# A change to a kernel

A Trainium2 kernel in raw Bass. Each change is traced through the code before it is run; then its result is given, and at the end why.

## The inputs

From the reference program:

~~~python
D_MODEL = 1024
BATCH = 1
SEQ = 1024
DEPTH = 1
DEC_BATCH = 8
DEC_SEQ = 4
PAST_LEN = 8192
PAGE_SIZE = 128
HEAD_DIM = 64
N_HEADS = 8
D_ATTN = N_HEADS * HEAD_DIM
D_CONV = D_MODEL - D_ATTN
CONV_WIDTH = 3
WINDOWS = (128, 512, 2048)
DILATIONS = (1, 4, 16)
MAX_WINDOW = max(WINDOWS)
Q_BLOCK = 128
D_IN = 3 * D_ATTN + 3 * D_CONV
D_FF = -(-8 * D_MODEL // (3 * 256)) * 256
RMS_EPS = 1e-6
ATTN_SCALE = HEAD_DIM ** -0.5
NEG_INF = -1e30
kernel_name = "hymba_longnet_shortconv_step"
_drawn_inputs = setup_inputs
def setup_inputs(seed: int = 0) -> dict:
    key = jax.random.key(seed)
    ks = jax.random.split(key, 16)
    f32 = jnp.float32
    n_buf = min(MAX_WINDOW, PAST_LEN)
    def nrm(k, shape, scale):
        return jax.random.normal(k, shape, f32) * scale
    return {
        'x_prompt': nrm(ks[0], (BATCH, SEQ, D_MODEL), 1.0),
        'x_sample': nrm(ks[1], (DEC_BATCH, DEC_SEQ, D_MODEL), 1.0),
        'state_attn_k': nrm(ks[2], (DEPTH, DEC_BATCH, n_buf, N_HEADS, HEAD_DIM), 1.0),
        'state_attn_v': nrm(ks[3], (DEPTH, DEC_BATCH, n_buf, N_HEADS, HEAD_DIM), 1.0),
        'state_conv': nrm(ks[4], (DEPTH, DEC_BATCH, CONV_WIDTH - 1, D_CONV), 1.0),
        'norm_mix_g': 1.0 + nrm(ks[5], (DEPTH, D_MODEL), 0.01),
        'w_in': nrm(ks[6], (DEPTH, D_MODEL, D_IN), D_MODEL ** -0.5),
        'w_conv': nrm(ks[7], (DEPTH, CONV_WIDTH, D_CONV), CONV_WIDTH ** -0.5),
        'w_out': nrm(ks[8], (DEPTH, D_ATTN + D_CONV, D_MODEL), (D_ATTN + D_CONV) ** -0.5),
        'norm_ffn_g': 1.0 + nrm(ks[9], (DEPTH, D_MODEL), 0.01),
        'w_gate': nrm(ks[10], (DEPTH, D_MODEL, D_FF), D_MODEL ** -0.5),
        'w_up': nrm(ks[11], (DEPTH, D_MODEL, D_FF), D_MODEL ** -0.5),
        'w_down': nrm(ks[12], (DEPTH, D_FF, D_MODEL), D_FF ** -0.5),
        'norm_final_g': 1.0 + nrm(ks[13], (D_MODEL,), 0.01),
    }
def setup_inputs(seed=0):
    import zlib
    import numpy as np
    out = dict(_drawn_inputs(seed))
    spreads = {}
    factors = {'norm_mix_g': 3.827,
     'norm_ffn_g': 39.864,
     'norm_final_g': 30.028,
     'state_attn_k': 2.942,
     'state_attn_v': 3.572}
    for name, (base, spread) in spreads.items():
        noise = np.random.default_rng([zlib.crc32(name.encode()), seed]).standard_normal(out[name].shape)
        drawn = base * np.exp(spread * noise) if base else spread * noise
        out[name] = __import__('jax').numpy.asarray(drawn.astype(out[name].dtype))
    for name, factor in factors.items():
        out[name] = (out[name] * factor).astype(out[name].dtype)
    return out
~~~

## The kernel

This version passes the check below. Parts that the changes do not touch are left out, as marked.

~~~python
from contextlib import ExitStack
import numpy as np
import concourse.bass as bass
from concourse import mybir
F32 = mybir.dt.float32
F32R = mybir.dt.float32r
I32 = mybir.dt.int32
I16 = mybir.dt.int16
ALU = mybir.AluOpType
ACT = mybir.ActivationFunctionType
AX = mybir.AxisListType
P = 128
D = 1024
KT = D // P
PROMPT = 1024
NB, NT = 8, 4
SAMP = NB * NT
TOK = PROMPT + SAMP
NC = 3
CH = TOK // NC
HEADS, HD = 8, 64
DA = HEADS * HD
PAST = 2048
FF = 2816
EPS = 1e-6
LN2, LN3 = float(np.log(2.0)), float(np.log(3.0))
MASKED = -1e30
FT = FF // P
HK = FT // 2
HT = TOK // 2
QC = TOK // 4
SLOPE = [2.0 ** -(h + 1) for h in range(HEADS)]
FAR = 1536
KEYS = 4 * FAR // 16 + PAST - FAR
KBLK = KEYS // P
ROW = KEYS + SAMP
HALF = ROW // 2
QK_UNITS, V_UNITS, CONV_UNITS, OUT_UNITS = 8, 4, 12, 8
CONV0 = QK_UNITS + V_UNITS
OUT0 = CONV0 + CONV_UNITS
FFN0 = OUT0 + OUT_UNITS
RING = 3
# ... lines 43 to 49 stand in the diff
V_JOBS = 2 * VT
CONV_JOBS = CONV_UNITS * NC
IN_JOBS = QK_JOBS + V_JOBS + CONV_JOBS
def f32(ap):
    return ap.bitcast(F32)
def build(nc, xT, w, gains, taps, conv_state, state_k, state_v, yT, kT, v_out, conv_tail):
    with ExitStack() as ctx:
        def sb(name, shape, dt=F32):
            return ctx.enter_context(nc.sbuf_tensor(name, shape, dt))
        def sem(name):
            return ctx.enter_context(nc.semaphore(name))
        with nc.sbuf_tensor("qk_place", [P, KT * TOK], F32R) as qk_place:
            pass
        resid = sb("resid", [P, KT * TOK])
        res = resid[:, :].rearrange("p (k t) -> p k t", k=KT)
        ident = sb("ident", [P, P])
        ones = sb("ones", [P, P])
        g_sb = sb("g_sb", [P, 3, KT])
        r_last = sb("r_last", [P, 4, 3])
        r_half = sb("r_half", [P, 2, 6])
        with nc.sbuf_tensor("late", [P, 2, KT, TOK], F32) as late:
            pass
        with nc.sbuf_tensor("combo", [P, 2, 4, 4 * HT], F32R) as combo:
            pass
        act_hi = sb("act_hi", [P, KT, TOK], F32R)
        act_lo = sb("act_lo", [P, KT, TOK], F32R)
        with nc.sbuf_tensor("early", [P, 2, 4, TOK], F32) as early:
            pass
        with nc.sbuf_tensor("combo_b", [P, 2, 2, 4 * HT], F32R) as combo_b:
            pass
# ... lines 80 to 128 left out
        MOVING = {"P1": A11, "P2": A12, "P3": S4, "P4": A22, "P5": S1, "P6": S2, "P7": S3}
# ... lines 130 to 272 left out
        mean_sq, y_done, last_done = sem("mean_sq"), sem("y_done"), sem("last_done")
# ... lines 274 to 308 left out
        def half_unit(f, product):
            if f == 0:
                return raw("gate" if product == "G" else "up", f)
# ... lines 312 to 314 left out
            g, u = raw("gate", f), raw("up", f)
            first_t, second_t = weight_t(f)
            return {"P1": g[:, 0:512], "P2": g[:, 512:1024], "P6": second_t, "P7": u[:, 0:512], "P5": first_t,
                    "P4": g[:, 512:1024], "P3": u[:, 512:1024]}[product]
# ... lines 319 to 331 left out
        def first_gate_ready(eng, f):
            if f in PAIRED:
                eng.wait_ge(sub_put, sub_no(f - f % 2, "A", "p3") - (1 if f % 2 == 0 else 0))
            else:
                eng.wait_ge(gate1, GATED[f])
        def second_gate_ready(eng, f):
            if f in PAIRED:
                eng.wait_ge(sub_put, sub_no(f - f % 2, "B", "p3") - (1 if f % 2 == 0 else 0))
            else:
                eng.wait_ge(gate2, GATED[f])
# ... lines 342 to 374 left out
        def out_half(product, m):
            n, h = {"P1": (m, 0), "P2": (m, 0), "P6": (m, 1), "P4": (m, 1), "P5": (m + 4, 1), "P7": (m + 4, 1),
                    "P3": (m + 4, 0)}[product]
# ... lines 378 to 389 left out
        def _(sp):
# ... lines 391 to 422 left out
            def store_parts(j):
# ... lines 424 to 427 left out
                for x, part in enumerate((row_hi, row_lo)):
                    sp.dma_start(qk_d[n, x, :, tk], f32(part[j % OUT_RING][:, 0:m])).then_inc(rows_stored[j % OUT_RING], 16)
# ... lines 430 to 538 left out
            for product in ("P6", "P4"):
# ... lines 540 to 548 left out
            def load_raw(what, f):
                at, no = RAW_AT[what, f], RAW_NO[what, f]
                if no == 1 and at < STAGE:
                    sp.wait_ge(w_split, 2 * (FFN0 - STAGE + at) + 2)
                elif no > 1:
                    was, g = RAW_LOADS[at][no - 2]
                    for key in raw_used(was, g):
                        split_ready(sp, key)
                    if was == "gate" and g in PAIRS:
                        sp.wait_ge(pair_sum, pair_sums(g, "second", 3))
                sp.dma_start(raws[at], w[FFN0 + LOAD[what, f]]).then_inc(raw_in[at], 16)
            def store_hidden(h, f):
                sp.wait_ge((hidden1, hidden2)[h], f + 1)
                if f >= 2:
                    sp.wait_ge(h_out[h][f % 2], 16 * (f // 2))
                sp.dma_start(h_d[h, :, f, :].rearrange("p (x t) -> p x t", x=2), b2_of(f) if h else b1[f % 2]
                             ).then_inc(h_out[h][f % 2], 16)
            def put_away(k):
                sp.dma_start(res_d[:, k, :], res[:, k, :]).then_inc(scratch_out, 16)
            def load_hidden(name, piece):
                i, j = int(name[1]) - 1, int(name[2]) - 1
                k, n = 4 * piece, 3 if piece == 2 else 4
                f = HK * j + k
                sp.dma_start(place(HOME[name][k], n).rearrange("p (k t) -> p k t", k=n),
                             h_d[i, :, f:f + n, :]).then_inc(part_in_a[name][piece], 16)
            def load_down(n):
                s = STEP_ORDER[n]
                i, k = divmod(s, HK)
                if n >= DOWN_RAWS:
                    low_ready(sp, STEP_ORDER[n - DOWN_RAWS], 0)
                product = DOWN_PRODUCTS[i]
                if product in W_PLAIN:
                    x, y = W_PLAIN[product]
                    source = w[DOWN0 + HK * x + k][:, 512 * y:512 * y + 512]
                else:
                    source = t_d[k][:, 512 * W_SUMS[product]:512 * W_SUMS[product] + 512]
                sp.dma_start(down_words(s), source).then_inc(down_in[n % DOWN_RAWS], 16)
            for f in range(2):
                load_raw("gate", f)
                load_raw("up", f)
# ... lines 589 to 615 stand in the diff
                store_hidden(1, a - 1)
                load_raw(*(("gate", n) if n < PAIR_END else ("up", n)))
                load_raw(*(("up", n) if n < PAIR_END else ("gate", n)))
                if n < PAIR_END:
                    load_raw("gate", n + 1)
                load_raw("up", n + 1)
                store_hidden(0, a)
                store_hidden(1, a)
            store_hidden(0, PAIR_END - 1)
            store_hidden(1, PAIR_END - 1)
            load_raw("gate", FT - 1)
            sp.wait_ge(sub_done, SUBS * len(PAIRS))
            split_ready(sp, (PAIR_END - 2, "B4"))
            for k in range(KT):
                sp.dma_start(res[:, k, :], res_d[:, k, :]).then_inc(x_in[k], 16)
            store_hidden(0, FT - 2)
            store_hidden(1, FT - 2)
            sp.wait_ge(sums_added, 16 * 20)
            split_ready(sp, (FT - 2, "P3"))
            split_ready(sp, (FT - 2, "P7"))
            load_down(0)
            load_down(1)
            sp.wait_ge(gate_done, GATE_NO[FT - 1, "P1"])
            load_hidden("a11", 0)
            split_ready(sp, (FT - 1, "P5"))
            load_down(2)
            split_ready(sp, (FT - 1, "P6"))
            sp.wait_ge(t_made, T_BASE[FT - 1] + 4)
            load_down(3)
            split_ready(sp, (FT - 1, "P4"))
            load_down(4)
            load_down(5)
            split_ready(sp, (FT - 1, "P3"))
# ... lines 649 to 651 left out
            sp.wait_ge(gate_done, GATE_NO[FT - 1, "P2"])
            load_hidden("a11", 1)
            sp.wait_ge(gate_done, GATE_NO[FT - 1, "P6"])
# ... lines 655 to 662 left out
            store_hidden(0, FT - 1)
            store_hidden(1, FT - 1)
# ... lines 665 to 682 left out
        def _(pool):
# ... lines 684 to 736 left out
            def add_block(product, x, y, part):
                ks = slice(3 * part, min(3 * part + 3, HK))
# ... lines 739 to 785 left out
            def weight_low(f, product):
                pool.wait_ge(half_hi, HI_NO[f, product])
                cols_ = half_slots(f, product)
                pool.tensor_tensor(w_lo_row[:, cols_], half_unit(f, product), f32(w_hi_row[:, cols_]), ALU.subtract
                                   ).then_inc(half_split, 1)
            def down_lows(s):
                for x, (source, (hi, lo)) in enumerate(((down_words(s), down_weights(s)), (down_source(s), down_moving(s)))):
                    pool.wait_ge(down_high, 2 * AT[s] + x + 1)
                    pool.tensor_tensor(lo, source, f32(hi), ALU.subtract).then_inc(pool_low, 1)
            def weight_sums(f):
                g, u = raw("gate", f), raw("up", f)
                raw_ready(pool, "gate", f)
                raw_ready(pool, "up", f)
                if f == PAIR_END:
                    split_ready(pool, (f - 2, "P5"))
                    pool.wait_ge(pair_sum, pair_sums(f - 2, "second", 3))
                elif f > 1:
                    split_ready(pool, (f - 1, "P5"))
                    split_ready(pool, (f - 1, "P6"))
                    pool.wait_ge(t_made, T_BASE[f])
                pool.tensor_tensor(t1, u[:, 0:512], g[:, 0:512], ALU.subtract).then_inc(t_made, 1)
                pool.wait_ge(t_made, T_BASE[f] + 1)
                pool.tensor_tensor(t2, u[:, 512:1024], t1, ALU.subtract).then_inc(t_made, 1)
                pool.tensor_tensor(u[:, 0:512], u[:, 512:1024], u[:, 0:512], ALU.subtract).then_inc(t_made, 1)
            def last_weight_sum(f):
                g = raw("gate", f)
                split_ready(pool, (f, "P2"))
                pool.wait_ge(t_made, T_BASE[f] + 3)
                pool.tensor_tensor(g[:, 512:1024], g[:, 512:1024], t2, ALU.subtract).then_inc(t_made, 1)
            def second_hidden(f):
                pool.wait_ge(silu2, f + 1)
                pool.wait_ge(up2, f)
                pool.tensor_tensor(b2_of(f), b2_of(f), b3_of(f), ALU.mult).then_inc(hidden2, 1)
            def third_sum(f):
                u = raw("up", f)
                pool.wait_ge(pair_sum, pair_sums(f, "t", 0))
                pool.tensor_tensor(u[:, 0:512], u[:, 512:1024], u[:, 0:512], ALU.subtract).then_inc(t_made, 1)
            def pair_ahead(a):
                weight_low(a, "P1")
                weight_low(a + 1, "P1")
                weight_low(a, "A1")
                second_hidden(a - 2) if a > PAIR_FIRST else second_hidden(a - 1)
                third_sum(a)
                weight_low(a, "P6")
                weight_low(a, "A2")
                if a > PAIR_FIRST:
                    second_hidden(a - 1)
                third_sum(a + 1)
                weight_low(a + 1, "P6")
            pool.wait_ge(pv_done, STEPS // 2)
            straight(OUT0 + 3)
            straight(OUT0 + 4)
            straight(OUT0 + 5)
            pool.wait_ge(sums_copied, 64)
            add_block("P4", 1, 1, 0)
            straight(OUT0 + 6)
            add_block("P4", 1, 1, 1)
            straight(OUT0 + 7)
            add_block("P4", 1, 1, 2)
            add_block("P4", 1, 1, 3)
            weight_low(0, "G")
            weight_low(0, "U")
            weight_sums(1)
            weight_low(1, "P1")
            weight_low(1, "P2")
            last_weight_sum(1)
            weight_low(1, "P7")
            weight_low(2, "P1")
            weight_low(1, "P4")
            weight_low(1, "P6")
            weight_low(1, "P3")
            second_hidden(1)
            last_weight_sum(2)
# ... lines 859 to 873 stand in the diff
                for x, product in PAIR_ORDER[6:]:
                    weight_low(a + x, product)
                    if (x, product) == (0, "P7"):
                        if 0 <= part < 4:
                            add_block("P7", 1, 1, part)
                        elif part >= 4:
                            add_block("P6", 1, 1, part - 4)
                        if part == 0:
                            pool.wait_ge(sums_added, 16 * 9)
                    elif (x, product) == (1, "P5"):
                        if 0 <= part < 4:
                            add_block("P4", 1, 0, part)
                        elif part == 4:
                            add_block("P6", 1, 1, 3)
                if a + 2 < PAIR_END:
                    pair_ahead(a + 2)
            f = PAIR_END
            weight_low(f, "P1")
            weight_sums(f)
            weight_low(f, "P2")
            last_weight_sum(f)
            second_hidden(f - 2)
            weight_low(f, "P6")
            weight_low(f, "P7")
            second_hidden(f - 1)
            weight_low(f, "P5")
            weight_low(f, "P4")
            weight_low(f, "P3")
            weight_low(f + 1, "P1")
            weight_sums(f + 1)
            weight_low(f + 1, "P2")
            last_weight_sum(f + 1)
            for product in ("P6", "P7", "P5"):
                weight_low(f + 1, product)
            second_hidden(f)
            weight_low(f + 1, "P4")
            weight_low(f + 1, "P3")
            for step in range(POOL_STEPS - 1):
                down_lows(step)
            second_hidden(f + 1)
# ... lines 914 to 923 left out
        def _(pe):
# ... lines 925 to 1032 left out
            def scores(t):
# ... lines 1034 to 1046 left out
                for x, half in enumerate(sorted(score_halves(t))):
# ... lines 1048 to 1094 left out
            def out_job(j):
# ... lines 1096 to 1107 left out
                for i, k in enumerate((4, 5, 6, 7, 0, 1, 2, 3)):
# ... lines 1109 to 1208 left out
            def last_columns(q):
# ... lines 1210 to 1212 left out
                for i, o in enumerate(HALF_TILES):
# ... lines 1214 to 1221 left out
            def final_columns():
                pe.wait_ge(last_ss, 21)
                for i, o in enumerate(HALF_TILES):
# ... lines 1225 to 1227 left out
                for i, o in enumerate(HALF_TILES):
# ... lines 1229 to 1231 left out
            def last_rows(q):
# ... lines 1233 to 1235 left out
                for i, o in enumerate(HALF_TILES):
                    mm = pe.transpose(ps[:, ROW_BANK[q], o:o + P], wide[3 * (q % 2) + i], ident[:, :])
                mm.then_inc(last_spread, 1)
            def half_columns(h):
                pe.wait_ge(h_ss, HALF_END[h])
                for x in range(2):
                    for i, o in enumerate(HALF_TILES):
# ... lines 1243 to 1246 left out
            def half_rows(h):
                pe.wait_ge(half_broad, 6 * h + 6)
                for x in range(2):
                    for i, o in enumerate(HALF_TILES):
# ... lines 1251 to 1258 left out
            def plain_job(product):
                bank = {"G1": 6, "U1": 2, "G2": 0, "U2": 2}[product]
                split_ready(pe, (0, product[0]))
                if product == "G1":
                    pe.wait_ge(y_done, KT)
                elif product == "U1":
                    pe.wait_ge(h_done, OUT_JOBS)
                elif product == "G2":
                    pe.wait_ge(y_done, 2 * KT)
# ... lines 1268 to 1287 left out
            def gate_job(f, product):
                bank = {"P2": 4, "P4": 0, "P7": 0}.get(product, 6 if f % 2 else 2)
                split_ready(pe, (f, product))
                if product == "P1":
# ... lines 1292 to 1297 left out
                elif product == "P2":
# ... lines 1299 to 1301 left out
                    elif f == PAIR_END:
                        pe.wait_ge(sub_put, SUBS * len(PAIRS))
                    else:
                        pe.wait_ge(gate1, GATED[f - 1])
                elif product == "P7":
                    if f == 1:
                        pe.wait_ge(silu2, 1)
                    elif PAIR_FIRST < f <= PAIR_END:
                        pe.wait_ge(p7_kept, f - 1)
                        pe.wait_ge(u3_made, f - PAIR_FIRST)
                    else:
                        pe.wait_ge(gate2, GATED[f - 1])
                elif product == "P6":
# ... lines 1315 to 1317 left out
                elif product == "P3":
                    pe.wait_ge(up2, f)
                elif product == "P4":
# ... lines 1321 to 1324 left out
                first = product in ("P1", "P2", "P7")
# ... lines 1326 to 1335 left out
            def sub_jobs(a, name):
# ... lines 1337 to 1339 left out
                for i, p in enumerate(SUB_SLOTS[name[1]]):
# ... lines 1341 to 1358 left out
            def bank_free(i, m):
                if i:
                    pe.wait_ge(down_put, TILES[i] - 4 + m + 1)
                elif m == 0:
                    pe.wait_ge(gate2, GATED[FT - 1])
                elif m == 1:
                    pe.wait_ge(hidden1, FT - 1)
                elif m == 2:
                    pe.wait_ge(gate1, GATED[FT - 1])
# ... lines 1368 to 1404 left out
            for what in ORDER:
# ... lines 1406 to 1441 left out
            for i, o in enumerate(HALF_TILES):
# ... lines 1443 to 1445 left out
        def _(act):
# ... lines 1447 to 1451 left out
            def combo_high(which, y, k, made):
                act.wait_ge(y_done, made)
# ... lines 1454 to 1587 left out
            def keep_p1(f):
                act.wait_ge(gate_done, GATE_NO[f, "P1"])
                if f >= 2:
                    act.wait_ge(h_out[0][f % 2], 16 * (f // 2))
                copy(b1[f % 2], two_banks(bank_of(f))).then_inc(p1_kept, 1)
            def keep_u2(f):
                act.wait_ge(gate_done, GATE_NO[f, "P6"])
                if f not in PAIRED:
                    act.wait_ge(h_out[1][(f - 1) % 2], 16 * ((f - 1) // 2 + 1))
                elif f > PAIR_FIRST:
                    act.wait_ge(h_out[1][f % 2], 16 * (f // 2))
                copy(b2_of(f), two_banks(bank_of(f))).then_inc(u2_kept, 1)
            def keep_p7(f):
                act.wait_ge(gate_done, GATE_NO[f, "P7"])
                if f > 1:
                    act.wait_ge(hidden2, f - 1 if f in PAIRED else f)
                if f in PAIRED:
                    act.wait_ge(u3_made, f - PAIR_FIRST + 1)
                copy(b3_of(f), two_banks(0)).then_inc(p7_kept, 1)
            def silu_first(f):
                if f:
                    first_gate_ready(act, f)
                    act.activation(b1[f % 2], b1[f % 2], ACT.Silu).then_inc(silu1, 1)
                else:
                    act.wait_ge(gate_done, GATE_NO[0, "G1"])
                    act.wait_ge(half_spread, 2)
                    act.activation(b1[0], two_banks(6), ACT.Silu).then_inc(silu1, 1)
            def silu_second(f):
                if f:
                    second_gate_ready(act, f)
                    act.activation(b2_of(f), b2_of(f), ACT.Silu).then_inc(silu2, 1)
                else:
                    act.wait_ge(gate_done, GATE_NO[0, "G2"])
                    act.activation(b2, two_banks(0), ACT.Silu).then_inc(silu2, 1)
            def weight_high(f, product):
                free_slots(act, POS[f, product], 1 if f else 2)
                if product in ("G", "P1", "P2"):
                    raw_ready(act, "gate", f)
                elif product in ("U", "P3"):
                    raw_ready(act, "up", f)
                elif product == "A1":
                    raw_ready(act, "gate", f)
                elif product == "A4":
                    raw_ready(act, "gate", f + 1)
                elif product[0] in "AB":
                    group = "first" if product[0] == "A" else "second"
                    if product[1] in "23":
                        act.wait_ge(pair_sum, pair_sums(f, group, 2 if product[1] == "2" else 3))
                    else:
                        act.wait_ge(pair_sum, pair_sums(f + (product == "B4"), "fourth", 0))
                elif f in PAIRED and product == "P7":
                    act.wait_ge(t_made, THIRD_BASE + f - PAIR_FIRST + 1)
                elif f in PAIRED:
                    act.wait_ge(pair_sum, pair_sums(f, "t", ("P5", "P6").index(product)))
                else:
                    act.wait_ge(t_made, T_BASE[f] + ("P5", "P6", "P7", "P4").index(product) + 1)
                copy(w_hi_row[:, half_slots(f, product)], half_unit(f, product)).then_inc(half_hi, 1)
            def down_highs(s):
# ... lines 1646 to 1648 left out
                if s in EXTRA_NO:
                    if product == "P4":
# ... lines 1651 to 1658 left out
                if product in ("P1", "P2", "P4"):
# ... lines 1660 to 1691 left out
            weight_high(1, "P1")
            weight_high(1, "P2")
            silu_first(0)
# ... lines 1695 to 1699 left out
            keep_p1(1)
            weight_high(2, "P1")
            for k in range(4):
                combo_high(S3, s3_f, k, S3_AT[k])
            silu_second(0)
            weight_high(1, "P4")
            weight_high(1, "P6")
            for k in range(2):
                combo_high(S2, y11, k, S2_AT[k])
            keep_p7(1)
# ... lines 1710 to 1714 left out
            weight_high(2, "P2")
            weight_high(1, "P5")
            silu_first(1)
            act.wait_ge(dve_lo, 20)
            for k in range(2):
                combo_high(S4, y12, k, S4_AT[k])
            keep_u2(1)
            weight_high(2, "P7")
            weight_high(2, "P6")
            weight_high(1, "P3")
            for k in range(2, 4):
                combo_high(S4, y12, k, S4_AT[k])
            silu_second(1)
            keep_p1(2)
            weight_high(2, "P5")
            weight_high(2, "P4")
            weight_high(2, "P3")
            keep_u2(2)
            def block_high(group, n):
                act.wait_ge(act_sums, 8 * group + (3, 5, 6, 8)[n])
                which = ("s3", "s1", "s2", "s4")[n]
                copy(second[group][which][0], block_f[(2, 1, 0, 2)[n]]).then_inc(hi_done, 1)
            def next_high(a, n):
                if a < PAIR_END:
                    weight_high(a + PAIR_ORDER[n][0], PAIR_ORDER[n][1])
                else:
                    weight_high(a, PRODUCTS_AHEAD[n])
            silu_first(2)
            keep_p7(2)
            weight_high(3, "P1")
            weight_high(3, "P2")
            weight_high(3, "P6")
            weight_high(3, "P7")
# ... lines 1748 to 1781 stand in the diff
                weight_high(a + 1, "P7")
                silu_first(a)
# ... lines 1784 to 1791 stand in the diff
                weight_high(a, "B4")
                keep_p7(a + 1)
                weight_high(a + 1, "P3")
                next_high(a + 2, 0)
                next_high(a + 2, 1)
                silu_second(a)
                next_high(a + 2, 2)
# ... lines 1799 to 1805 stand in the diff
                silu_first(f)
                weight_high(f + 1, "P1")
                keep_u2(f)
                weight_high(f + 1, "P2")
                keep_p7(f)
                weight_high(f + 1, "P6")
                weight_high(f + 1, "P7")
                silu_second(f)
                weight_high(f + 1, "P5")
                weight_high(f + 1, "P4")
            keep_p1(FT - 1)
            weight_high(FT - 1, "P3")
            silu_first(FT - 1)
            keep_u2(FT - 1)
            down_highs(0)
            down_highs(1)
            keep_p7(FT - 1)
            down_highs(2)
            down_highs(3)
            silu_second(FT - 1)
            down_highs(4)
            down_highs(5)
            def late_square(h, m):
                act.wait_ge(down_put, (TILES[4] - 4, TILES[6] - 4)[h] + m + 1)
                if h == 0 and m == 0:
                    for i in range(2):
                        act.wait_ge(h_out[0][i], 16 * HK)
                        act.wait_ge(h_out[1][i], 16 * HK)
                if m == 3:
# ... lines 1835 to 1883 left out
        def _(dve):
# ... lines 1885 to 1939 left out
            def normal(out, k, kk, h):
                dve.wait_ge(half_spread, h + 1)
                dve.scalar_tensor_tensor(out[:, k, :].rearrange("p (x t) -> p x t", x=2),
                                         res[:, kk, half(h)].rearrange("p (x t) -> p x t", x=2), g_sb[:, 1, kk:kk + 1],
                                         two_banks(RSTD_BANK[h]), ALU.mult, ALU.mult).then_inc(y_done, 1)
            def combined(out, x, y, k, op, made):
                dve.wait_ge(y_done, made)
                dve.tensor_tensor(out[:, k, :], x[:, k, :], y[:, k, :], op).then_inc(y_done, 1)
# ... lines 1948 to 2262 left out
            def first_gate(f):
                dve.wait_ge(gate_done, GATE_NO[f, "P2"])
                dve.wait_ge(p1_kept, f)
                dve.tensor_tensor(b1[f % 2], two_banks(4), b1[f % 2], ALU.add).then_inc(gate1, 1)
            def second_up(f):
                dve.wait_ge(gate_done, GATE_NO[f, "P5"])
                dve.wait_ge(p7_kept, f)
                dve.tensor_tensor(b3_of(f), two_banks(6 if f % 2 else 2), b3_of(f), ALU.add).then_inc(up2, 1)
            def second_gate(f):
                dve.wait_ge(gate_done, GATE_NO[f, "P4"])
                dve.wait_ge(u2_kept, f)
                dve.tensor_tensor(b2, two_banks(0), b2, ALU.add).then_inc(gate2, 1)
            def first_hidden(f):
                dve.wait_ge(gate_done, GATE_NO[f, "P3" if f else "U1"])
                dve.wait_ge(silu1, f + 1)
                dve.tensor_tensor(b1[f % 2], two_banks(6 if f % 2 else 2), b1[f % 2], ALU.mult).then_inc(hidden1, 1)
# ... lines 2279 to 2287 left out
            def third_weight_sum():
                g, u = raw("gate", 2), raw("up", 2)
                raw_ready(dve, "gate", 2)
                raw_ready(dve, "up", 2)
                split_ready(dve, (1, "P5"))
                split_ready(dve, (1, "P6"))
                dve.wait_ge(t_made, 4)
                dve.tensor_tensor(t1, u[:, 0:512], g[:, 0:512], ALU.subtract).then_inc(t_made, 1)
            def third_weight_sums():
                u = raw("up", 2)
# ... lines 2298 to 2318 left out
            def pair_first_sum(f):
                g, u = raw("gate", f), raw("up", f)
                first_t = weight_t(f)[0]
                raw_ready(dve, "gate", f)
                raw_ready(dve, "up", f)
# ... lines 2324 to 2329 left out
            def pair_second_sum(f):
                u = raw("up", f)
# ... lines 2332 to 2362 left out
            def block_step(group, n):
                base = 8 * group
                (x11, x12), (x21, x22) = ([corner(group, kq, tq) for kq in range(2)] for tq in range(2))
                f0, f1, f2 = block_f
                def step(out, x, y, op, after=0):
                    if after:
                        dve.wait_ge(act_sums, base + after)
                    dve.tensor_tensor(out, x, y, op).then_inc(act_sums, 1)
                if n == 0:
                    if group == 0:
                        dve.wait_ge(scratch_out, 16 * KT)
                    dve.wait_ge(dve_lo, FIRST_PARTS + 4 * group)
                    step(f0, f32(x11[0]), f32(x11[1]), ALU.add)
                    step(f1, f32(x21[0]), f32(x21[1]), ALU.add)
                    step(f2, f0, f1, ALU.subtract, 2)
                elif n == 1:
                    block_low(group, 0)
                    dve.wait_ge(dve_lo, FIRST_PARTS + 4 * group + 1)
                    step(f2, f32(x22[0]), f32(x22[1]), ALU.add)
                    step(f1, f1, f2, ALU.add, 4)
                    step(f0, f1, f0, ALU.subtract, 5)
                elif n == 2:
                    block_low(group, 1)
                    step(f2, f32(x12[0]), f32(x12[1]), ALU.add)
                    block_low(group, 2)
                    step(f2, f2, f0, ALU.subtract, 7)
                else:
                    block_low(group, 3)
# ... lines 2391 to 2409 left out
            def down_lows(s):
                for x, (source, (hi, lo)) in enumerate(((down_words(s), down_weights(s)), (down_source(s), down_moving(s)))):
# ... lines 2412 to 2496 left out
            first_hidden(0)
# ... lines 2498 to 2505 left out
            first_gate(1)
            combined(y21, y21, y22, 0, ALU.add, Y22_AT[0])
            plain_hidden()
            combined(y21, y21, y22, 1, ALU.add, Y22_AT[1])
            combined(y11, y21, y11, 0, ALU.subtract, S1_AT[0])
            combined(y21, y21, y22, 2, ALU.add, Y22_AT[2])
            combined(y11, y21, y11, 1, ALU.subtract, S1_AT[1])
            combined(y21, y21, y22, 3, ALU.add, Y22_AT[3])
            combined(y11, y21, y11, 2, ALU.subtract, S1_AT[2])
            combined(y11, y21, y11, 3, ALU.subtract, S1_AT[3])
            for k in range(4):
                combo_low(20, y11, S2, k)
            for k in range(4):
                combo_low(24, y21, S1, k)
            first_low(2, "P2")
            first_low(1, "P5")
            for k in range(4):
                combined(y12, y12, y11, k, ALU.subtract, S2_AT[k])
            third_weight_sum()
            third_weight_sums()
            second_gate(1)
            first_low(2, "P7")
            first_low(2, "P6")
            second_up(1)
            for k in range(4):
                combo_low(28, y12, S4, k)
            first_hidden(1)
            first_gate(2)
            second_up(2)
            second_gate(2)
# ... lines 2536 to 2570 stand in the diff
                third_up(a)
# ... lines 2572 to 2579 stand in the diff
                put_sub(a, "B", "p2")
                third_up(b)
                put_sub(a, "B", "p6")
                put_sub(a, "B", "p7")
                second_up(b)
                if more:
                    pair_first_sum(n)
                put_sub(a, "B", "p5")
                put_sub(a, "B", "p4")
                if more:
                    pair_second_sum(n)
                first_hidden(a)
                if more:
                    first_pair_sum(n, "first")
                    second_pair_sum(n, "first")
                put_sub(a, "B", "p3")
                if more:
                    third_pair_sum(n, "first")
                first_hidden(b)
                if more:
                    fourth_pair_sum(n, "first")
                    pair_first_sum(n + 1)
                    pair_second_sum(n + 1)
            for f in range(PAIR_END, FT):
                first_gate(f)
                second_up(f)
                second_gate(f)
                first_hidden(f)
            for k in range(HK):
                hidden_sums(k)
# ... lines 2610 to 2679 left out
QK_ORDER = [(n, c) for n in range(QK_UNITS) for c in range(NC)]
OUT_ORDER = [(n, c) for c in range(4) for n in (0, 1)] + [(2, c) for c in range(4)] + [
    (n, c) for h in range(2) for n in range(3, OUT_UNITS) for c in (2 * h, 2 * h + 1)]
OUT_JOBS = len(OUT_ORDER)
HALF_END = [max(j for j, (n, c) in enumerate(OUT_ORDER) if c // 2 == h) + 1 for h in range(2)]
COLUMNS_BEHIND, ROWS_BEHIND = HALF_END[0] + 1, HALF_END[0] + 3
RSTD_BANK = [6, 0]
HALF_TILES = [0, P, QC - P]
CONV_RING = 5
OUT_RING = 4
IN_BANK = 2
OWN_BANK = IN_BANK + (VT - 1) % 6
STEPS = 4 * KT
FIRST_KEYS_BEHIND = [1, 2]
SCORES_BEHIND = {1: (0, 1), 5: (2, 3)}
LATE_SCORES_BEHIND = {3: (4, 5), 11: (6, 7)}
VALUES_BEHIND = {3: (0, 1, 2), 11: (3, 4, 5, 6), 18: (7, 8, 9), 22: (10, 11, 12), 25: (13,)}
VALUE_ROOM = [0, 1, 2, 3, 0, 1, 2, 0, 1, 4, 0, 1, 4, 0]
VALUES_LOADED = [16, 16, 32, 32, 32, 32, 48, 48, 48, 80, 64, 64, 112, 80]
VALUES_GONE = [0, 0, 0, 0, 1, 2, 3, 5, 6, 7, 8, 9, 10, 11]
PRODUCTS = ["P1", "P2", "P6", "P7", "P5", "P4", "P3"]
FIRST_GATES = [(0, "G1"), (0, "U1"), (1, "P1"), (1, "P2"), (0, "G2"), (0, "U2"), (1, "P7"), (2, "P1"), (1, "P4"), (1, "P6"),
               (2, "P2"), (1, "P5"), (2, "P7"), (2, "P6"), (1, "P3"), (2, "P5"), (2, "P4"), (2, "P3")]
FIRST_POS = {(0, "G"): 0, (0, "U"): 2, (1, "P1"): 4, (1, "P2"): 5, (1, "P7"): 10, (2, "P1"): 11, (1, "P4"): 6, (1, "P6"): 7,
             (2, "P2"): 8, (1, "P5"): 9, (2, "P7"): 12, (2, "P6"): 13, (1, "P3"): 14, (2, "P5"): 15, (2, "P4"): 16, (2, "P3"): 17}
SUB_SLOTS = {"1": ("p1", "p2"), "2": ("p6", "p7"), "3": ("p5", "p4"), "4": ("p3",)}
SUB_ORDER = [p for name in "1234" for p in SUB_SLOTS[name]]
SUBS = 2 * len(SUB_ORDER)
BLOCK_LOWS = {"p7": 1, "p5": 2, "p6": 3, "p3": 4}
PAIR_ORDER = [(0, "P1"), (1, "P1"), (0, "A1"), (0, "P6"), (0, "A2"), (1, "P6"), (0, "A3"), (0, "P7"), (0, "A4"), (0, "P5"),
# ... lines 2710 to 2716 stand in the diff
DOWN0 = FFN0 + len(LOADS)
RAW_AT = {(what, f): (2 * f + x) % 3 for f in range(PAIR_FIRST) for x, what in enumerate(("gate", "up"))}
RAW_AT.update({(what, f): 2 * (1 - x) + f % 2 for f in PAIRED for x, what in enumerate(("gate", "up"))})
# ... lines 2720 to 2726 stand in the diff
POS, GATE_NO, HI_NO, LO_NO, GATE_AT, SUB_AT = {}, {}, {}, {}, {}, {}
DVE_LOWS = [(2, "P2"), (1, "P5"), (2, "P7"), (2, "P6")]
def sub_no(a, name, p):
    return SUBS * ((a - PAIR_FIRST) // 2) + len(SUB_ORDER) * "AB".index(name) + SUB_ORDER.index(p) + 1
def pair_sums(f, kind, i):
    b = f % 2
    if kind == "first" and f > PAIR_FIRST and i == 3:
        return 14 * ((f - PAIR_FIRST) // 2) + 6
    return 14 * ((f - PAIR_FIRST) // 2) + {"t": 6 * b + 1, "first": 3, "fourth": 9 + b, "second": 11}[kind] + i
def lay_out():
    pos, no, splits = 0, 0, []
    for what in ORDER:
        if what[1][0] not in "AB":
            no += 1
            GATE_NO[what] = no
    for what in ORDER:
        if what[0] == 0:
            if what[1][1] == "1":
                POS[0, what[1][0]] = at = FIRST_POS[0, what[1][0]]
                splits.append((0, what[1][0]))
                GATE_AT[at] = GATE_AT[at + 1] = GATE_NO[0, what[1][0] + "2"]
                pos += 2
        else:
            POS[what] = FIRST_POS.get(what, pos)
            if what in GATE_NO:
                GATE_AT[POS[what]] = GATE_NO[what]
            else:
                SUB_AT[POS[what]] = sub_no(what[0], what[1][0], SUB_SLOTS[what[1][1]][-1])
            splits.append(what)
            pos += 1
    HI_NO.update({key: i + 1 for i, key in enumerate(splits)})
    LO_NO.update({key: i + 1 for i, key in enumerate(k for k in splits if k not in DVE_LOWS)})
    return pos
DOWN_POS = lay_out()
DOWN_PRODUCTS = ["P1", "P6", "P5", "P3", "P2", "P7", "P4"]
CHAIN_STARTS = ["P1", "P2", "P7"]
# ... lines 2763 to 2767 left out
DOWN_FROM = {"P1": "a11", "P6": "a11", "P5": "s1", "P3": "s1", "P2": "a12", "P7": "a21", "P4": "a22"}
W_PLAIN = {"P1": (0, 0), "P3": (1, 1), "P2": (1, 0)}
W_SUMS = {"P5": 0, "P7": 1, "P4": 2, "P6": 3}
MINUS = ["P5", "P3", "P7"]
# ... lines 2772 to 2777 left out
SUMS_NO = {(n, k): 3 * k + x for k in range(HK) for n, x in (("P5", 1), ("P7", 2), ("P6", 3))}
SUMS_NO.update({("P3", k): 3 * HK + k + 1 for k in range(HK)})
SPLIT = ["P2", "P4"]
# ... lines 2781 to 2783 left out
RING_NO = {x: r for r, x in enumerate(RING_STEPS)}
def step_order():
    out = []
    for i, product in enumerate(DOWN_PRODUCTS):
# ... lines 2788 to 2793 left out
AT = {x: n for n, x in enumerate(STEP_ORDER)}
# ... lines 2795 to 2799 left out
def raw_used(what, f):
    if f == 0:
        return [(0, "G" if what == "gate" else "U")]
    if what == "up":
        return [(f, "P3"), (f, "P7")]
    if f in PAIRED:
        return [(f, "B1") if f % 2 == 0 else (f - 1, "B4")]
    return [(f, "P4")]
# ... lines 2808 to 2811 left out
FIRST_LOWS = {"P7": 16, "P6": 20, "P5": 24, "P3": 28}
# ... lines 2813 to 2885 left out
def weight_units(w_in, w_out, w_gate, w_up, w_down):
# ... lines 2887 to 2895 left out
    units += [tile({"gate": w_gate, "up": w_up}[what], P * f) for what, f in LOADS]
# ... lines 2897 to 2934 left out
~~~

## The check

Each version is built for the chip and then run in the instruction-level simulator with its race detector on. The run must end, and the outputs must be finite and agree with the reference within bounds. A version can fail by a data race, a semaphore race, a deadlock, NaN or inf, wrong values, a read of memory that it has not written, or a refusal by the build. The simulator fills memory that was never written with NaN and refuses most reads of bytes that still belong to an earlier tile. The race detector takes semaphore waits and drains, with what follows from them, as order. Queue order serves between TensorE's matmuls and transposes, except in the row-tile case below; on another engine it does not order a compute instruction's write after an earlier compute instruction's read, whatever the distance. It also counts as data races, when nothing orders them, two engines on one PSUM bank and 32-partition quadrant, reads included; two matmuls from different row tiles of one tiling mode into one bank and quadrant; and two Pool instructions in which different Q7 cores both read or both write the same 16 partitions, the cores being counted from each operand's start partition. A wait on an engine's compute instruction covers its earlier compute instructions. Most reads of SBUF or PSUM bytes last written under another tensor's name are refused, padding included.

## Change 1, to the kernel above

~~~diff
--- before.py
+++ after.py
@@ -43,7 +43,7 @@
 STAGE = 2
 SLOTS = 2 * RING
 RAWS = 4
-PAIR_FIRST, PAIR_END = 4, 20
+PAIR_FIRST, PAIR_END = 6, 20
 PAIRS = list(range(PAIR_FIRST, PAIR_END, 2))
 QK_JOBS = QK_UNITS * NC
 VT = PROMPT // P + 1
@@ -589,27 +589,34 @@
             load_raw("gate", 2)
             store_hidden(0, 0)
             store_hidden(1, 0)
-            sp.wait_ge(y_done, 2 * KT)
-            put_away(0)
-            put_away(1)
             load_raw("up", 2)
             load_raw("gate", 3)
             store_hidden(1, 1)
+            put_away(0)
+            put_away(1)
+            load_raw("up", 3)
             put_away(2)
             put_away(3)
-            load_raw("up", 3)
+            store_hidden(0, 1)
+            load_raw("gate", 4)
             put_away(4)
             put_away(5)
-            store_hidden(0, 1)
-            load_raw("gate", 4)
-            put_away(6)
-            put_away(7)
             store_hidden(0, 2)
             store_hidden(1, 2)
             load_raw("up", 4)
+            put_away(6)
+            put_away(7)
+            load_raw("gate", 5)
+            store_hidden(0, 3)
+            store_hidden(1, 3)
+            load_raw("up", 5)
+            load_raw("up", 6)
             sp.wait_ge(scratch_out, 16 * KT)
-            load_raw("gate", 5)
-            load_raw("up", 5)
+            load_raw("gate", 7)
+            store_hidden(0, 4)
+            store_hidden(1, 4)
+            load_raw("up", 7)
+            load_raw("gate", 6)
             for a in PAIRS:
                 n = a + 2
                 store_hidden(0, a - 1)
@@ -859,15 +866,16 @@
             weight_low(2, "P5")
             weight_low(2, "P4")
             weight_low(2, "P3")
-            weight_low(3, "P1")
-            weight_sums(3)
-            weight_low(3, "P2")
-            last_weight_sum(3)
-            for product in ("P6", "P7", "P5"):
-                weight_low(3, product)
-            second_hidden(2)
-            weight_low(3, "P4")
-            weight_low(3, "P3")
+            for f in range(3, PAIR_FIRST):
+                weight_low(f, "P1")
+                weight_sums(f)
+                weight_low(f, "P2")
+                last_weight_sum(f)
+                for product in ("P6", "P7", "P5"):
+                    weight_low(f, product)
+                second_hidden(f - 1)
+                weight_low(f, "P4")
+                weight_low(f, "P3")
             pair_ahead(PAIR_FIRST)
             for a in PAIRS:
                 part = (a - PAIR_FIRST) // 2 - 1
@@ -1748,34 +1756,46 @@
             silu_second(2)
             weight_high(3, "P5")
             weight_high(3, "P4")
-            keep_p1(3)
-            weight_high(3, "P3")
-            silu_first(3)
+            for f in (3, 4):
+                keep_p1(f)
+                weight_high(f, "P3")
+                silu_first(f)
+                weight_high(f + 1, "P1")
+                keep_u2(f)
+                weight_high(f + 1, "P2")
+                block_high(0, 2 * f - 6)
+                keep_p7(f)
+                weight_high(f + 1, "P6")
+                block_high(0, 2 * f - 5)
+                weight_high(f + 1, "P7")
+                silu_second(f)
+                weight_high(f + 1, "P5")
+                weight_high(f + 1, "P4")
+            keep_p1(5)
+            weight_high(5, "P3")
+            silu_first(5)
             next_high(PAIR_FIRST, 0)
-            block_high(0, 0)
-            keep_u2(3)
-            block_high(0, 1)
-            keep_p7(3)
+            block_high(1, 0)
+            keep_u2(5)
             next_high(PAIR_FIRST, 1)
-            block_high(0, 2)
+            block_high(1, 1)
+            keep_p7(5)
             next_high(PAIR_FIRST, 2)
+            block_high(1, 2)
             next_high(PAIR_FIRST, 3)
             next_high(PAIR_FIRST, 4)
-            silu_second(3)
-            block_high(0, 3)
+            silu_second(5)
+            block_high(1, 3)
             next_high(PAIR_FIRST, 5)
             for a in PAIRS:
                 keep_p1(a)
+                if a > PAIR_FIRST:
+                    next_high(a, 5)
                 keep_p1(a + 1)
-                if a == PAIR_FIRST:
-                    block_high(1, 0)
                 weight_high(a, "A3")
                 weight_high(a, "P7")
                 weight_high(a, "A4")
                 keep_u2(a)
-                if a == PAIR_FIRST:
-                    block_high(1, 1)
-                    block_high(1, 2)
                 weight_high(a, "P5")
                 weight_high(a, "B1")
                 keep_u2(a + 1)
@@ -1784,8 +1804,6 @@
                 weight_high(a, "B2")
                 keep_p7(a)
                 weight_high(a + 1, "P5")
-                if a == PAIR_FIRST:
-                    block_high(1, 3)
                 silu_first(a + 1)
                 weight_high(a, "B3")
                 weight_high(a, "P3")
@@ -1799,7 +1817,8 @@
                 next_high(a + 2, 3)
                 silu_second(a + 1)
                 next_high(a + 2, 4)
-                next_high(a + 2, 5)
+                if a + 2 == PAIR_END:
+                    next_high(a + 2, 5)
             for f in range(PAIR_END, FT - 1):
                 keep_p1(f)
                 weight_high(f, "P3")
@@ -2536,35 +2555,41 @@
             first_hidden(2)
             first_gate(3)
             block_step(0, 0)
+            second_up(3)
+            second_gate(3)
+            first_hidden(3)
             block_step(0, 1)
-            second_up(3)
+            first_gate(4)
+            block_step(0, 2)
+            second_up(4)
+            second_gate(4)
+            first_hidden(4)
+            block_step(0, 3)
+            block_step(1, 0)
+            first_gate(5)
+            block_step(1, 1)
+            second_up(5)
             pair_first_sum(PAIR_FIRST)
             pair_second_sum(PAIR_FIRST)
+            block_step(1, 2)
             first_pair_sum(PAIR_FIRST, "first")
             second_pair_sum(PAIR_FIRST, "first")
             third_pair_sum(PAIR_FIRST, "first")
             fourth_pair_sum(PAIR_FIRST, "first")
-            block_step(0, 2)
-            second_gate(3)
-            first_hidden(3)
+            second_gate(5)
+            first_hidden(5)
             pair_first_sum(PAIR_FIRST + 1)
             pair_second_sum(PAIR_FIRST + 1)
-            block_step(0, 3)
+            block_step(1, 3)
             for a in PAIRS:
                 b, n = a + 1, a + 2
                 more = n < PAIR_END
-                if a == PAIR_FIRST:
-                    block_step(1, 0)
                 put_sub(a, "A", "p1")
                 put_sub(a, "A", "p2")
                 pair_fourth_sum(a)
-                if a == PAIR_FIRST:
-                    block_step(1, 1)
                 put_sub(a, "A", "p6")
                 put_sub(a, "A", "p7")
                 pair_fourth_sum(b)
-                if a == PAIR_FIRST:
-                    block_step(1, 2)
                 put_sub(a, "A", "p5")
                 put_sub(a, "A", "p4")
                 first_pair_sum(a, "second")
@@ -2572,8 +2597,6 @@
                 second_pair_sum(a, "second")
                 put_sub(a, "A", "p3")
                 third_pair_sum(a, "second")
-                if a == PAIR_FIRST:
-                    block_step(1, 3)
                 second_up(a)
                 fourth_pair_sum(a, "second")
                 put_sub(a, "B", "p1")
@@ -2710,7 +2733,7 @@
               (0, "B1"), (1, "P7"), (0, "B2"), (1, "P5"), (0, "B3"), (0, "P3"), (0, "B4"), (1, "P3")]
 PRODUCTS_AHEAD = ["P1", "P2", "P6", "P7", "P5", "P4"]
 PAIRED = range(PAIR_FIRST, PAIR_END)
-ORDER = FIRST_GATES + [(3, n) for n in PRODUCTS] + [(a + x, n) for a in PAIRS for x, n in PAIR_ORDER] + [
+ORDER = FIRST_GATES + [(f, n) for f in range(3, PAIR_FIRST) for n in PRODUCTS] + [(a + x, n) for a in PAIRS for x, n in PAIR_ORDER] + [
     (f, n) for f in range(PAIR_END, FT) for n in PRODUCTS]
 LOADS = [(what, f) for f in range(FT) for what in ("gate", "up")]
 LOAD = {what: i for i, what in enumerate(LOADS)}
@@ -2720,7 +2743,7 @@
 RAW_AT.update({("up", PAIR_END): 2, ("gate", PAIR_END): 0, ("up", FT - 1): 1, ("gate", FT - 1): 0})
 RAW_LOADS = [[what for what in RAW_AT if RAW_AT[what] == at] for at in range(RAWS)]
 RAW_NO = {what: i + 1 for loads in RAW_LOADS for i, what in enumerate(loads)}
-GATED = {f: i + 1 for i, f in enumerate((1, 2, 3, 20, 21))}
+GATED = {f: i + 1 for i, f in enumerate((1, 2, 3, 4, 5, 20, 21))}
 THIRD_BASE = 4 * (PAIR_FIRST - 1)
 T_BASE = {f: 4 * (i - 1) + (len(PAIRED) if f >= PAIR_END else 0) for f, i in GATED.items()}
 BLOCK_SUMS, FIRST_PARTS = 16, 32
~~~

### Trace

1. Hunks in order.
- `PAIR_FIRST` goes from 4 to 6. This changes `PAIRS`, `PAIRED`, `RAW_AT`, the sum bases and the paired trip count.
- SP: `sp.wait_ge(y_done, 2 * KT)` is removed. `put_away` is spread out, and the loads and stores of f=3..5 and the first pair are reordered (`raws`, `res`, `raw_in`, `h_out`, `scratch_out`).
- Pool: the single pass for f=3 becomes a loop over 3..5.
- ACT: a loop over f=3,4 and a tail for 5. `block_high` groups 0 and 1 move before the pairs, and `next_high(a, 5)` moves after `keep_p1(a)`.
- DVE: the same spread for `block_step`, with group 1 out of the pair loop.
- Tables: `ORDER` and `GATED` gain f=4 and f=5.

2. Counters. `GATED` = {1:1, 2:2, 3:3, 4:4, 5:5, 20:6, 21:7}. `THIRD_BASE` = 20. `T_BASE[3..5]` = 8, 12, 16; `T_BASE[20]` = 4·5+14 = 34 and `T_BASE[21]` = 38. Pool and DVE make 20 sums for f=1..5 and 14 third sums, which gives 34. These agree.

3. Does `put_away(0)` read `res` before it is final, now that the `y_done` wait is gone? SP first executes `store_hidden(1, 1)`, which waits `hidden2` >= 2. `second_hidden(1)` waits `silu2` >= 2. `silu_second(1)` follows `second_gate(1)` on DVE, and `silu_second(0)` waited for G2, whose job waits `y_done` 2·KT. A wait on an engine's compute instruction covers its earlier compute instructions and what follows from the waits it had passed, so that chain orders the read.

4. Raw slots. Slot 0 holds gate0, up1, gate3, up4, up6. Slot 1 holds up0, gate2, up3, gate5, up7. Slot 2 holds gate1, up2, gate4, up5, gate6. Slot 3 starts with gate7. SP issues the loads in this order within each slot. Gate7, the first load of slot 3, follows the wait `scratch_out` 16·KT. up7 waits for the split of (5,P4), and gate6 for (5,P3) and (5,P7). Numbers and readers match.

5. Can `block_step(0, 0)` wait for ever on `scratch_out`? SP reaches `put_away(6)` after `store_hidden(1, 2)` and up4, and up4 needs the split of (3,P4). ACT makes that high part before `keep_p1(3)`. Pool makes the low part after `second_hidden(2)`, which needs `silu_second(2)`. The slot of (3,P4), position 23, needs (2,P3), whose `up2` >= 2 comes before `first_hidden(2)` on DVE. Nothing in this chain lies behind the block step.

6. ACT against DVE for f=3. `block_high(0, 0)` needs `act_sums` 3. `second_up(3)` needs `keep_p7(3)`, which stands behind it. `block_high(0, 1)` needs 5, from `block_step(0, 1)`, which follows `first_hidden(3)`. That needs (3,P3), already split, and `up2` 3. For f=4, `block_high(0, 2)` needs 6, which is made already. `block_high(0, 3)` needs 8 from `block_step(0, 2)`, whose lows use highs 1 and 2. No cycle.

7. f=5. `block_high(1, 0)` needs 11 from `block_step(1, 0)`, and it stands behind the (6,P1) high, which needs gate6. That load needs `store_hidden(1, 4)` and the splits of (5,P4), (5,P3) and (5,P7), all made before this point on ACT and by Pool's own order. `second_up(5)` needs `keep_p7(5)`, behind `block_high(1, 1)`, behind `block_step(1, 1)`: ordered. `silu_second(5)` needs `second_gate(5)`, which follows the pair sums; the highs before it need `pair_sum` up to 4, made by then.

8. Do block buffers survive into group 1? `block_step(1, 0)` waits `dve_lo` >= `FIRST_PARTS + 4`, so the fourth low of group 0 is done. `block_low` is left out; its wait on the high part cannot be seen. The diff leaves that relation unchanged.

9. `next_high(a, 5)` after `keep_p1(a)`: (a,P1) stands before (a+1,P6) in `PAIR_ORDER`, and the `h_out` wait is for the store of f=a-2. Neither needs the moved high. For a+2=20 the high stays in the old place. This closes.

10. What else hangs on the number of pairs? Pool has `part = (a - PAIR_FIRST) // 2 - 1`. With `PAIR_FIRST` 4 the pairs a=4..18 gave parts -1..6. Now a=6, 8, ..., 18 gives -1, 0, ..., 5, seven trips.
The body runs at (0,P7): parts 0..3 do `add_block("P7", 1, 1, part)`, and part >= 4 does `add_block("P6", 1, 1, part - 4)`. At (1,P5), parts 0..3 do `add_block("P4", 1, 0, part)`, and part 4 does `add_block("P6", 1, 1, 3)`.
Before: P6 pieces 0, 1, 2 from parts 4, 5, 6, plus piece 3. Now: a=16 is part 4 and gives pieces 0 and 3; a=18 is part 5 and gives piece 1. Part 6 never occurs. Piece 2, `ks = slice(6, 9)`, is not made in any printed line.

11. Who waits for it? SP has `sp.wait_ge(sums_added, 16 * 20)` before `load_down(0)`. The increments are in left-out lines, so they are calibrated from the printed waits. At part 0, just after the first P7 block, Pool waits 16·9; printed so far are four P4 blocks and one P7 block, five, so four more come from elsewhere. The passing version's total is 4 + (4 P4 + 4 P7 + 4 P4 + 4 P6) = 20, exactly the constant. With a missing P6 piece the total is 19·16 = 304 < 320.
No changed line adds another block; lines 914 to 923 are left out but belong to the passing version, where the count was already full.

12. Consequence. SP stops at `sums_added` 320, `load_down(0)` is never issued, the down highs wait on `down_in`, and the down matmuls and every `yT` store starve. If the count were somehow met, `t_d` rows for k=6..8 of P6 would lack this sum and values would be wrong, but the wait comes first.

13. Weighing: the reordering closes at the inspected lines; the dropped piece is certain on every schedule. The left-out waits of `pair_first_sum` and `block_low` leave a small chance of an earlier race. The forecast is a hang at SP's wait on `sums_added`, with wrong values as the second possibility.

Verdict before the run: it deadlocks (chance of passing: 4 in 100).

### Result

The version deadlocked.

~~~text
DeadlockException: Deadlock detected!
simulate(): machine quiescent with 51 timeline(s) still parked — deadlock:
  core 0 I-13385: parked on SemWait { wait: SyncWait { sync_type: semaphore, id: 148, ant_name: Some("down_in0"), wait_mode: sem_ge_imm, wait_value: Some(16), wait_reg: None }, receive_overhead_ns: 4 }
  core 0 I-15969: parked on SemWait { wait: SyncWait { sync_type: semaphore, id: 208, ant_name: Some("p7_kept"), wait_mode: sem_ge_imm, wait_value: Some(21), wait_reg: None }, receive_overhead_ns: 7 }
  core 0 I-1738: parked on SemWait { wait: SyncWait { sync_type: semaphore, id: 211, ant_name: Some("down_high"), wait_mode: sem_ge_imm, wait_value: Some(1), wait_reg: None }, receive_overhead_ns: 35 }
[cut]
~~~

## Trying a fix

Steps 10 to 12 found it. SP stands at `sums_added` 320 with 304 reachable, so `down_in0` stays below 16. The printed lines fit the rest: Pool awaits `down_high` 1, and `second_up(21)` awaits `p7_kept` 21. The message is cut. Part 5 must also add P6 piece 2.

~~~diff
--- before.py
+++ after.py
@@ -892,6 +892,6 @@
                         if 0 <= part < 4:
                             add_block("P4", 1, 0, part)
-                        elif part == 4:
-                            add_block("P6", 1, 1, 3)
+                        elif part >= 4:
+                            add_block("P6", 1, 1, 7 - part)
                 if a + 2 < PAIR_END:
                     pair_ahead(a + 2)
~~~

At (1,P5), part 4 still adds piece 3 and part 5 now adds piece 2. The printed calls become 16, and with the four other increments `sums_added` reaches 320. The P6 pieces cover disjoint tiles, and the wait for nine stands before all of them. The added block sits in the last pair, ahead of every down load. The remaining risk is a fault in the down phase that the hang hid, though its tables do not depend on the pair count. Chance of passing: 88 in 100.

The patched version passed the check.

The patched version passed, so the missing piece was the fault; it was not run on a chip. The patch cures it by restoring the work and gives up no part of the change. A call after the pair loop might also supply it; that was not run. "The four other increments" stand in left-out lines and are inferred from the printed waits. "its tables do not depend on the pair count" is false: `DOWN_POS = lay_out()` falls by 4, as 18 entries of one pair become 14.

## Why change 1 failed

The deciding rule comes from the code: a wait above the sum of all increments never passes. Before the change, eight trips of the pair loop gave `part` the values -1 to 6, so each P6 piece had a trip that selected it. Nothing else tied the trip count to the total that SP waits for. A chip would hang too; the debugging page of the Trainium skill names unsatisfiable semaphore waits as a cause of hangs (not run).

The trace in hindsight. Steps 10 and 11 decided it. One number is false. Step 7 says the highs before `silu_second(5)` "need `pair_sum` up to 4". The (6,A2) high, `next_high(PAIR_FIRST, 4)`, waits for `pair_sums(6, "first", 2)` = 3 + 2 = 5. DVE makes sums 1 to 6 before `second_gate(5)`, so that step's conclusion holds. Step 1 is also inexact: `block_high` group 0 already stood before the pair loop, and only group 1 moved out of it; nothing later rests on this. Step 11 inferred the increment per block and the four further increments, because those lines are left out; the pass of the patched version, which adds one block, agrees with that count. Step 8 rested on an unseen `block_low` wait. The patched version keeps the reordering, which settles the doubts about `put_away`, the block steps and the raw slots for this check only.

To carry over. When a constant shortens a loop, list every value of any index derived from the trip number, and recount the work items it selects against the fixed totals that other engines wait for.
